# A change to a kernel

A Trainium2 kernel in raw Bass. Each change is traced through the code before it is run; then its result is given, and at the end why.

## The inputs

From the reference program:

~~~python
D_MODEL = 1024
BATCH = 1
SEQ = 512
DEPTH = 2
N_A_LAYERS = DEPTH // 2
N_B_LAYERS = DEPTH - N_A_LAYERS
PLE_DIM = 256
NORM_EPS = 1e-6
DN_HEADS = 8
DN_DK = 128
DN_DV = 128
DN_CONV = 4
DN_CHUNK = 64
DN_QK = DN_HEADS * DN_DK
DN_V = DN_HEADS * DN_DV
DN_IN = 2 * DN_QK + 2 * DN_V + 2 * DN_HEADS
DIL_CONFIGS = ((128, 1), (512, 4), (2048, 16))
N_ATT_GROUPS = len(DIL_CONFIGS)
HEAD_DIM = 128
Q_PER_GROUP = 4
KV_PER_GROUP = 2
Q_REP = Q_PER_GROUP // KV_PER_GROUP
ATT_BLOCK = 128
ALIBI_MAX = 8.0
Q_WIDTH = N_ATT_GROUPS * Q_PER_GROUP * HEAD_DIM
KV_WIDTH = N_ATT_GROUPS * 2 * KV_PER_GROUP * HEAD_DIM
ATT_OUT = Q_PER_GROUP * HEAD_DIM
MOE_GROUPS = 4
MOE_EXPERTS_PER_GROUP = 8
MOE_EXPERTS = MOE_GROUPS * MOE_EXPERTS_PER_GROUP
MOE_TOPK = 2
MOE_HIDDEN = 512
MOE_BLOCK = 128
kernel_name = 'yoco_deltanet_dilated_hmoe'
~~~

## The kernel

This version passes the check below. Parts that the changes do not touch are left out, as marked.

~~~python
from contextlib import ExitStack
import concourse.bass as bass
from concourse import mybir
import numpy as np
F32 = mybir.dt.float32
BF16 = mybir.dt.bfloat16
I32 = mybir.dt.int32
ACT = mybir.ActivationFunctionType
ALU = mybir.AluOpType
AX = mybir.AxisListType
P = 128
D = 1024
SEQ = 512
NT = SEQ // P
DC = D // P
HALF = 512
EPS = 1e-6
PLE = 256
HEADS, DK = 8, 128
CONV = 4
QKV = 3 * HEADS * DK
GROUPS, QPG, KVPG, HD = 3, 4, 2, 128
# ... lines 23 to 44 left out
class Ring:
# ... lines 46 to 52 left out
    def arrived(self, pe, slot, i=0):
        pe.wait_ge(self.landed[slot], (self.takes[slot] + 1 + i) * 16)
# ... lines 55 to 61 left out
def bcast(ap, axis, n):
    shape = list(ap.shape)
    shape.insert(axis, n)
    return ap.unsqueeze(axis).to_broadcast(shape)
PIECES, SLOTS_IN_RING = 6, 10
TURN = 5
GATE = 0
# ... lines 69 to 78 left out
    for m, (w, chunks) in enumerate(((k.w1, DC), (k.w3, DC), (k.w2, FC))):
# ... lines 80 to 85 left out
def prefetch_experts(sp, k, layer, slots=range(RING)):
# ... lines 87 to 96 left out
def gate(k, layer, half):
# ... lines 98 to 103 left out
def norm_semaphores(k, tag):
    s = Net()
    (s.ss, s.ss_odd, s.var, s.std, s.rstd, s.xn, s.xn_odd, s.turned, s.xnT, s.xnT_odd) = (
        k.sem(f"{tag}_{name}") for name in
        ("ss", "ss_odd", "var", "std", "rstd", "xn", "xn_odd", "turned", "xnT", "xnT_odd"))
    return s
def norm_chunk(pe, s, c):
    pe.wait_ge(s.xnT_odd if c % 2 else s.xnT, c // 2 + 1)
# ... lines 112 to 119 left out
def norm_scalar_rows(act, k, s, arrived=None, tiles=range(0, NT, 2)):
    for t in tiles:
        if arrived:
            act.wait_ge(*arrived[t])
        act.activation(k.xn[:, t, :], k.H[:, t, :], ACT.Square, accum_out=k.ss[:, t:t + 1]).then_inc(s.ss, 1)
    act.wait_ge(s.var, 1)
    act.activation(k.std[:, :], k.var[:, :], ACT.Sqrt).then_inc(s.std, 1)
    act.wait_ge(s.rstd, 1)
    for t in range(1, NT, 2):
        act.activation(k.xn[:, t, :], k.H[:, t, :], ACT.Copy, scale=k.rstd[:, t:t + 1]).then_inc(s.xn_odd, 1)
def load_sqrt_table(act, k):
    act.activation(k.scrap[:, :], k.eps, ACT.Sqrt)
# ... lines 132 to 138 left out
def norm_vector_rows(dve, k, s, arrived=None, tiles=range(1, NT, 2)):
    for t in tiles:
        if arrived:
            dve.wait_ge(*arrived[t])
        dve.tensor_tensor_reduce(k.xn[:, t, :], k.H[:, t, :], k.H[:, t, :], 1.0, 0.0, ALU.mult, ALU.add,
                                 accum_out=k.ss[:, t:t + 1]).then_inc(s.ss_odd, 1)
    dve.wait_ge(s.ss_odd, len(tiles))
    dve.wait_ge(s.ss, NT - len(tiles))
    dve.tensor_scalar(k.var[:, :], k.ss[:, :], 1.0 / D, EPS, ALU.mult, ALU.add).then_inc(s.var, 1)
    dve.wait_ge(s.std, 1)
    dve.reciprocal(k.rstd[:, :], k.std[:, :]).then_inc(s.rstd, 1)
    dve.wait_ge(s.rstd, 1)
    for t in range(0, NT, 2):
        dve.tensor_scalar(k.xn[:, t, :], k.H[:, t, :], k.rstd[:, t:t + 1], None, ALU.mult).then_inc(s.xn, 1)
def squares_scalar(act, k, s, t):
    act.activation(k.xn[:, t, :], k.H[:, t, :], ACT.Square, accum_out=k.ss[:, t:t + 1]).then_inc(s.ss, 1)
def squares_vector(dve, k, s, t):
    dve.tensor_tensor_reduce(k.xn[:, t, :], k.H[:, t, :], k.H[:, t, :], 1.0, 0.0, ALU.mult, ALU.add,
                             accum_out=k.ss[:, t:t + 1]).then_inc(s.ss_odd, 1)
# ... lines 158 to 180 left out
def norm_tensor(pe, k, s, fresh=True, chunks=range(DC), banks=DC):
    for t in range(NT):
        if fresh:
            pe.wait_ge(s.xn_odd if t % 2 else s.xn, t // 2 + 1)
        for c in chunks:
            if t == 0 and c >= banks:
                norm_chunk(pe, s, c - banks)
            last = pe.transpose(k.bank[c % banks][:, t * P:(t + 1) * P], k.xn[:, t, c::DC], k.ident)
            if t == NT - 1:
                last.then_inc(s.turned, 1)
def gate_semaphores(k):
    g = norm_semaphores(k, "dg")
# ... lines 193 to 207 left out
        last = pe.matmul(k.bank[2 + j][part_of(j), :], k.w_ab[:, c, :], k.xnT[:, c, :], start=(c < PARTS),
                         stop=(c >= DC - PARTS), skip_group_check=True)
# ... lines 210 to 215 left out
        last = pe.matmul(k.bank[2][:, t * 2 * HEADS:(t + 1) * 2 * HEADS], k.by_gate[:, t * P:(t + 1) * P], k.folded[:, :],
                         start=True, stop=True)
    last.then_inc(g.ab, 1)
def gates_pool(pool, k, g):
# ... lines 220 to 222 left out
    for j in range(1, PARTS):
        if j > 1:
            pool.wait_ge(g.folds, j - 1)
        pool.tensor_tensor(k.folded[:, :], first, k.ident[:, part_of(j)], ALU.add).then_inc(g.folds, 1)
        first = k.folded[:, :]
def gates_sums(pe, k, g):
# ... lines 229 to 231 left out
    pe.matmul(k.bank[3][:, NT * HEADS:2 * NT * HEADS], k.ones, glog, start=True, stop=True).then_inc(g.sums, 1)
def gates_scalar(act, k, g):
# ... lines 234 to 236 left out
    act.activation(k.consts_b[:, 0, :], k.ones, ACT.Copy).then_inc(g.cb, 1)
    act.activation(k.consts_b[:, 1, :], k.before, ACT.Copy).then_inc(g.cb, 1)
    act.wait_ge(g.parts, 1)
    act.wait_ge(g.cleared, 1)
    for j in range(1, PARTS, 2):
        act.activation(k.by_gate[part_of(j), :], k.bank[2 + j][part_of(j), :], ACT.Copy).then_inc(g.part_odd, 1)
# ... lines 243 to 245 left out
    act.activation(k.beta[:, :, :], ab[:, :, 0:HEADS], ACT.Exp, scale=-1.0).then_inc(g.eb, 1)
    act.activation(k.sp[:, :, :], k.sp[:, :, :], ACT.Exp, scale=-1.0).then_inc(g.es, 1)
    act.wait_ge(g.es, 1)
    act.activation(k.sp[:, :, :], k.sp[:, :, :], ACT.Ln, bias=1.0).then_inc(g.ln, 1)
    act.wait_ge(g.sums, 1)
# ... lines 251 to 335 left out
def delta(k, loads, following):
# ... lines 337 to 339 left out
    R = k.R
    bank = k.bank
# ... lines 342 to 347 left out
    with nc_block(k) as block:
        @block.tensor
        def _(pe):
# ... lines 351 to 398 left out
            def keys(h, rest):
# ... lines 400 to 422 left out
                last.then_inc(s.turned, 1)
# ... lines 424 to 522 left out
        def _(dve):
            def conv(x, out, at, arrived, stepped, finished):
                which, h = at
                tap = lambda n: k.conv_w[:, which, h * CONV + n:h * CONV + n + 1]
                dve.wait_ge(*arrived)
# ... lines 528 to 539 left out
            def decays(h):
                dve.tensor_copy(k.glogB[:, :, :], bcast(head_of(k.glog, h), 2, P)).then_inc(s.gB, 1)
            def keys(h):
# ... lines 543 to 567 left out
                dve.tensor_tensor(L, L, bcast(head_of(k.beta, h), 2, P), ALU.mult).then_inc(s.L, 1)
# ... lines 569 to 571 left out
                dve.tensor_tensor(A, A, bcast(k.upto, 1, NT), ALU.mult).then_inc(s.A, 1)
# ... lines 573 to 575 left out
            def tokens(h):
# ... lines 577 to 595 left out
            def recur(h):
# ... lines 597 to 615 left out
                for t in range(NT - 1):
# ... lines 617 to 620 left out
                    else:
                        dve.wait_ge(s.St, 3 * h + t)
                        dve.scalar_tensor_tensor(new, old, head_of(k.eGlast, h)[:, t:t + 1], tile(bank[4], t),
                                                 ALU.mult, ALU.add).then_inc(s.St, 1)
# ... lines 625 to 641 left out
            for u in range(2 * NT):
                dve.wait_ge(done, u + 1)
                out = k.H[:, u % NT, u // NT * HALF:(u // NT + 1) * HALF]
                dve.tensor_tensor(out, out, bank[OUT_BANKS[u]][:, :], ALU.add).then_inc(added, 1)
        @block.scalar
        def _(act):
            def silu_qk(h):
                if h >= 2:
                    act.wait_ge(s.qg, h - 1)
                    act.wait_ge(s.turned, h - 1)
# ... lines 652 to 654 left out
                for j in range(2):
                    act.wait_ge(s.sil, 2 * h + j + 1)
                    act.activation(k.sqr[:, j, :], k.qk[:, h % 2, j, :], ACT.Square).then_inc(s.sq, 1)
# ... lines 658 to 665 left out
            def keys(h):
                for j in range(2):
                    act.wait_ge(s.ssq, 2 * h + j + 1)
                    act.activation(k.rnorm[:, j, :], bank[(2, 7)[j]][:, :], ACT.Ln, bias=k.eps[:, 0:1]).then_inc(s.ln, 1)
                for j in range(2):
                    act.wait_ge(s.ln, 2 * h + j + 1)
                    act.activation(k.rnorm[:, j, :], k.rnorm[:, j, :], ACT.Exp, scale=-0.5).then_inc(s.rn, 1)
                act.wait_ge(s.clip, 2 * h + 1)
                act.activation(k.L[:, h, :, :], k.L[:, h, :, :], ACT.Exp, scale=-1.0).then_inc(s.dec, 1)
# ... lines 675 to 682 left out
                act.wait_ge(s.turned, h + 1)
                act.activation(k.kt[:, h, :, :], four(bank[6][:, :]), ACT.Copy).then_inc(s.kt, 1)
            def root(h):
                act.wait_ge(s.oss, h + 1)
                act.activation(k.rnorm[:, 2, :], bank[2][:, :], ACT.Ln, bias=k.eps[:, 0:1],
                               scale=1.0 / DK).then_inc(s.ln_o, 1)
                act.wait_ge(s.ln_o, h + 1)
                act.activation(k.rnorm[:, 2, :], k.rnorm[:, 2, :], ACT.Exp, scale=-0.5).then_inc(s.rn_o, 1)
            def recur(h):
# ... lines 692 to 694 left out
                act.activation(k.nWT[:, :], bank[6][:, :], ACT.Copy, scale=-1.0).then_inc(s.nW, 1)
                for t in range(NT):
                    act.wait_ge(s.u, 4 * h + t + 1)
                    act.activation(k.us[:, t, :], tile(bank[3], t), ACT.Copy).then_inc(s.us, 1)
                act.wait_ge(s.o, h + 1)
                act.activation(k.osq[:, :], bank[7][:, :], ACT.Square).then_inc(s.osq, 1)
# ... lines 701 to 719 left out
        def _(sp):
            per = P // BLOCK
            def weights(h, what):
                landed = (s.qk_landed, s.vz_landed)[what]
                if h >= 2:
                    sp.wait_ge((s.proj_qk, s.proj_vz)[what], 2 * (h - 1))
                dst, src = load_half_head(k, h, what)
                sp.dma_start(dst, src).then_inc(landed[h % 2], 16)
# ... lines 728 to 753 left out
            def w_out(n):
                sp.wait_ge(*((s.proj_qk, 2 * HEADS) if n == 0 else (s.proj_vz, 2 * HEADS)))
                sp.dma_start(R.flat(n).rearrange("p (h n) -> p h n", h=HEADS),
                             k.w_out[:, :, n * HALF:(n + 1) * HALF]).then_inc(R.landed[n], 16)
# ... lines 758 to 786 left out
def feature_semaphores(k, tag):
    s = norm_semaphores(k, tag)
    (s.proj, s.sq, s.sums, s.ln, s.rn, s.out, s.scaled, s.vproj, s.v, s.xh, s.xh_odd, s.xq) = (
        k.sem(f"{tag}_{name}") for name in
        ("proj", "sq", "sums", "ln", "rn", "out", "scaled", "vproj", "v", "xh", "xh_odd", "xq"))
    return s
def attend_semaphores(k):
    s = Net()
    (s.S, s.biased, s.peak, s.exp, s.inv, s.prob, s.turned, s.PTa, s.PTb, s.O, s.out, s.dist, s.w_out, s.done,
     s.added) = (
        k.sem(f"at_{name}") for name in
        ("S", "biased", "peak", "exp", "inv", "prob", "turned", "PTa", "PTb", "O", "out", "dist", "w_out", "done",
         "added"))
    return s
def square(act, k, s, n, bank):
    act.wait_ge(s.proj, n + 1)
    if n >= 2:
        act.wait_ge(s.sums, n - 1)
    act.activation(k.sqr[:, n % 2, :], bank[:, :], ACT.Square).then_inc(s.sq, 1)
def root(act, k, s, n, bank):
    act.wait_ge(s.sums, n + 1)
    if n >= 2:
        act.wait_ge(s.out, n - 1)
    act.activation(k.rnorm[:, n % 2, :], bank[:, :], ACT.Ln, bias=k.eps, scale=1.0 / HD).then_inc(s.ln, 1)
    act.wait_ge(s.ln, n + 1)
    act.activation(k.rnorm[:, n % 2, :], k.rnorm[:, n % 2, :], ACT.Exp, scale=-0.5).then_inc(s.rn, 1)
# ... lines 813 to 820 left out
        out, bank, rnorm = in_residues(out), residues(bank[:, :]), residues(rnorm)
    else:
        bank = bank[:, :]
    dve.scalar_tensor_tensor(out, bank, gain, rnorm, ALU.mult, ALU.mult).then_inc(s.out, 1)
class Keys:
    def __init__(self, k, s):
        self.k, self.s = k, s
        self.heads = GROUPS * KVPG
    def weights(self, g):
        return self.k.R.flat(3 + g).rearrange("p (c n) -> p c n", c=DC)
    def units(self):
# ... lines 832 to 861 stand in the diff
                                     stop=(c == DC - 1))
                else:
                    last = pe.matmul(bank[6 + n % 2][:, 0:KVPG * HD], k.xnT[:, c, d * P:(d + 1) * P], w[:, 0, c, :],
                                     start=(c == 0), stop=(c == DC - 1))
# ... lines 866 to 893 stand in the diff
        for n, (strided, d) in enumerate(self.units()):
            dve.wait_ge(s.vproj, n + 1)
            if strided:
                dve.tensor_copy(k.V[:, 1:, d, :],
                                bank[6 + n % 2][:, :].rearrange("p (g n) -> p g n", g=2)).then_inc(s.v, 1)
            else:
                dve.tensor_copy(k.V[:, 0, d, :], bank[6 + n % 2][:, 0:KVPG * HD]).then_inc(s.v, 1)
def attention(k, load_out, following):
    kv, q, s = feature_semaphores(k, "kf"), feature_semaphores(k, "qf"), attend_semaphores(k)
    keys = Keys(k, kv)
    bank, R = k.bank, k.R
# ... lines 905 to 918 left out
    with nc_block(k) as block:
        @block.tensor
        def _(pe):
            def sums(n):
                pe.wait_ge(q.sq, n + 1)
                wait(pe, q.ln, n)
                pe.matmul(bank[SUMS][:, :], k.ones, k.sqr[:, n % 2, :], start=True, stop=True).then_inc(q.sums, 1)
            def project(n, chunks):
                g, qh = n % GROUPS, n // GROUPS
                w = R.flat(g).rearrange("p (c n) -> p c n", c=DC)[:, :, qh * HD:(qh + 1) * HD]
                if chunks[0] == 0:
                    if n < GROUPS:
                        R.arrived(pe, g)
                    if n >= 3:
                        pe.wait_ge(q.out, n - 2 if n < 5 else n - 1)
                for c in chunks:
                    if n == 0:
                        pe.wait_ge(kv.xq, c + 1)
                    if n == 2 and c == 0:
                        pe.wait_ge(kv.v, 2 * NT)
                    last = pe.matmul(bank_of(n)[:, :], w[:, c, :], k.xhT[:, c, :], start=(c == 0), stop=(c == DC - 1))
                    if c == DC - 1:
                        last.then_inc(q.proj, 1)
                    if n and c == 1:
                        sums(n - 1)
# ... lines 944 to 951 left out
            def scores(b):
                qh, d = blocks[b]
                head, tokens = qh // 2, slice(d * P, (d + 1) * P)
# ... lines 955 to 961 left out
            def turn(b):
# ... lines 963 to 966 left out
                last.then_inc(s.turned, 1)
            def combine(b):
# ... lines 969 to 973 left out
                for n in range(6):
                    v = k.V[:, 0, n] if n < 4 else k.V[:, n - 3, d]
                    weights = k.PTa[:, n * P:(n + 1) * P] if n < 4 else k.PTb[:, (n - 4) * P:(n - 3) * P]
# ... lines 977 to 983 left out
            pe.wait_ge(kv.out, keys.heads)
# ... lines 985 to 1022 left out
        def _(dve):
            def scaled(n):
                scaled_head(dve, k, q, n, k.qT[:, head_of_query(n), :], bank_of(n), gain_of(n), True)
            def biased(b):
# ... lines 1027 to 1029 left out
                if b >= 2:
                    dve.wait_ge(s.turned, b - 1)
# ... lines 1032 to 1042 left out
            def normalise(b):
                dve.wait_ge(s.exp, b + 1)
                dve.reciprocal(k.inv[:, b % 2:b % 2 + 1], k.total[:, b % 2:b % 2 + 1]).then_inc(s.inv, 1)
# ... lines 1046 to 1048 left out
            def add(out_bank, u, times):
# ... lines 1050 to 1054 left out
                dve.tensor_tensor(out, out, out_bank[:, :], ALU.add).then_inc(s.added, 1)
            keys.vector(dve)
            dve.tensor_scalar(k.g_kq[:, 1, :], k.g_kq[:, 1, :], HD ** -0.5, None, ALU.mult).then_inc(q.scaled, 1)
# ... lines 1058 to 1061 left out
            for b in range(-2, NB):
                if 0 <= b + 1 < NB:
                    biased(b + 1)
                if b >= 0:
                    dve.wait_ge(s.turned, b + 1)
# ... lines 1067 to 1078 left out
        def _(act):
            def exps(b):
                act.wait_ge(s.peak, b + 1)
                sc = k.sc[:, b % 2, :]
                act.activation(sc, sc, ACT.Exp, bias=k.peak[:, b % 2:b % 2 + 1],
                               accum_out=k.total[:, b % 2:b % 2 + 1]).then_inc(s.exp, 1)
# ... lines 1085 to 1089 left out
            for b in range(-2, NB):
                if b >= 0:
                    act.wait_ge(s.turned, b + 1)
                    wait(act, s.O, b)
                    act.activation(k.PTa, bank[TURNED][:, :], ACT.Copy).then_inc(s.PTa, 1)
# ... lines 1095 to 1098 left out
                if b >= 0:
                    act.wait_ge(s.O, b + 1)
                    act.activation(k.aoT[:, blocks[b][0], blocks[b][1]::4], bank[OUT][:, 0:P],
                                   ACT.Copy).then_inc(s.out, 1)
# ... lines 1103 to 1110 left out
def route_semaphores(k, layer):
    s = norm_semaphores(k, f"rt{layer}")
    (s.stored, s.tokens, s.logits, s.gdiff, s.gexp, s.ediff, s.eexp, s.chosen, s.ranks, s.most, s.steps, s.places,
     s.parts, s.extra, s.sums, s.cleared, s.both, s.even, s.odd, s.blank, s.p, s.product, s.kept) = (
# ... lines 1115 to 1120 left out
        last = pe.matmul(out[:, :], memory.inputs[:, c, t * P:(t + 1) * P], memory.weights[:, c, :],
                         start=(c == 0), stop=(c == 1))
    return last
def first_half(pe, k, s, tiles):
    for t in tiles:
# ... lines 1126 to 1129 left out
        from_p(pe, k, k.early_p, k.bank[6 + t % 2], t).then_inc(s.product, 1)
def keep_half(act, k, s, tiles):
    for t in tiles:
        act.wait_ge(s.product, t + 1)
        act.activation(k.product[:, t, :], k.bank[6 + t % 2][:, :], ACT.Copy).then_inc(s.kept, 1)
def route_tensor(pe, k, s, layer):
# ... lines 1136 to 1138 left out
        last = pe.matmul(k.bank[c % 2][c % 2 * ODD:c % 2 * ODD + LOGITS, :], k.w_router[:, layer, c, :], k.xnT[:, c, :],
                         start=(c < 2), stop=(c >= DC - 2), skip_group_check=True)
    last.then_inc(s.sums, 1)
# ... lines 1142 to 1156 left out
        last = pe.matmul(out, k.ones_b, k.M[:, u, :], start=(u == 0), stop=(u == NT - 1))
    last.then_inc(s.ranks, 1)
def route_scalar(act, k, s, layer):
# ... lines 1160 to 1166 left out
    act.wait_ge(s.rstd, 1)
    for t in range(1, NT, 2):
        act.activation(k.xn[:, t, :], k.H[:, t, :], ACT.Copy, scale=k.rstd[:, t:t + 1]).then_inc(s.xn_odd, 1)
    act.wait_ge(s.sums, 1)
    act.wait_ge(s.cleared, 1)
    act.activation(k.by_expert[0:LOGITS, :], k.bank[0][0:LOGITS, :], ACT.Copy).then_inc(s.even, 1)
# ... lines 1173 to 1178 left out
def route_vector(dve, k, s, layer):
# ... lines 1180 to 1188 left out
    dve.wait_ge(s.rstd, 1)
    for t in range(0, NT, 2):
        dve.tensor_scalar(k.xn[:, t, :], k.H[:, t, :], k.rstd[:, t:t + 1], None, ALU.mult).then_inc(s.xn, 1)
    dve.wait_ge(s.sums, 1)
# ... lines 1193 to 1196 left out
    dve.tensor_copy(k.aux[:, :, :, 0:2], bcast(places, 2, PAIRS)).then_inc(s.places, 1)
# ... lines 1198 to 1204 left out
    dve.tensor_tensor(k.gd[:, :, :], gl, bcast(k.gm[:, :], 2, MG), ALU.subtract).then_inc(s.gdiff, 1)
# ... lines 1206 to 1224 left out
    dve.tensor_tensor(k.M[:, :, :], k.oh1[:, :, :], k.oh2[:, :, :], ALU.add).then_inc(s.chosen, 1)
# ... lines 1226 to 1230 left out
def route_pool(pool, k, s):
    pool.memset(k.by_expert[32:ODD, :], 0.0).then_inc(s.cleared, 1)
    pool.wait_ge(s.cleared, 1)
    pool.tensor_tensor(k.both[:, :], k.ident[:, 0:LOGITS], k.ident[:, ODD:ODD + LOGITS], ALU.add).then_inc(s.both, 1)
    pool.memset(k.xg[:, :], 0.0).then_inc(s.blank, 1)
def weigh_tokens(dve, k, s):
# ... lines 1237 to 1247 left out
    weights = k.Wt[:, :, :].rearrange("p t (q e) -> p t q e", e=2)
# ... lines 1249 to 1251 left out
    dve.tensor_tensor(parts[:, :, :, :, 2], weights, parts[:, :, :, :, 1], ALU.subtract).then_inc(s.parts, 1)
# ... lines 1253 to 1260 left out
def store_rows(sp, k, s, layer):
    sp.dma_start(k.token[:, :], k.tokens).then_inc(s.tokens, 16)
    for t in range(NT):
        sp.wait_ge(s.xn_odd if t % 2 else s.xn, t // 2 + 1)
        sp.dma_start(k.rows[layer][t * P:(t + 1) * P, :], k.xn[:, t, :]).then_inc(s.stored, 16)
# ... lines 1266 to 1275 left out
def build_slots(dve, k, s, pair, i, alone=False):
# ... lines 1277 to 1281 left out
    dve.tensor_tensor(
        k.slot1h[:, :, :].rearrange("p t (e n) -> p t e n", e=2), bcast(ranks, 3, SLOTS),
        bcast(bcast(k.iota, 1, 2), 1, NT), ALU.is_equal).then_inc(s.slots, 1)
    dve.wait_ge(s.slots, i + 1)
    dve.tensor_scalar(ranks, ranks, float(SLOTS), None, ALU.subtract).then_inc(s.shift, 1)
def identify_tokens(pe, k, s, pair, i, alone=False):
    pe.wait_ge(s.slots, i + 1)
    if not alone:
        wait(pe, s.xT, 2 * i)
    for t in range(NT):
        last = pe.matmul(k.bank[4][:, 0:2], k.slot1h[:, t, :],
                         k.aux[:, t, bass.ds(pair, 1), 0:2].rearrange("p q s -> p (q s)"),
                         start=(t == 0), stop=(t == NT - 1))
# ... lines 1295 to 1297 left out
        last = pe.matmul(k.bank[5][:, 0:6], k.slot1h[:, t, :],
                         k.aux[:, t, bass.ds(pair, 1), 2:8].rearrange("p q s -> p (q s)"),
                         start=(t == 0), stop=(t == NT - 1))
    last.then_inc(s.weighed, 1)
def place_slots(dve, k, s, pair, i, alone=False):
    dve.wait_ge(s.ids, i + 1)
    held = k.held[:, bass.ds(pair, 1)]
    dve.tensor_reduce(held, k.bank[4][:, 0:2], AX.X, ALU.add).then_inc(s.held, 1)
    dve.wait_ge(s.held, i + 1)
    if not alone:
        wait(dve, s.xg, 16 * i)
    dve.tensor_scalar(k.index[:, :], held, float(ABSENT), None, ALU.add).then_inc(s.index, 1)
# ... lines 1310 to 1313 left out
        last = dve.tensor_reduce(k.slot_weight[half, bass.ds(pair, 1)], k.bank[5][half, 3 * e:3 * e + 3], AX.X, ALU.add)
    last.then_inc(s.weight, 1)
def fetch_rows(pool, k, s, layer, i, alone=False):
# ... lines 1317 to 1320 left out
    pool.indirect_dma_start(
        out=k.xg[:, :], out_offset=None, in_=k.rows[layer][:, :],
        in_offset=bass.IndirectOffsetOnAxis(ap=k.index[:, 0:1], axis=0),
        bounds_check=SEQ - 1, oob_is_err=False).then_inc(s.xg, 16)
def turn_rows(pe, k, s, i, half):
    if half == 0:
        pe.wait_ge(s.xg, 16 * (i + 1))
# ... lines 1328 to 1330 left out
        last = pe.transpose(k.bank[4 + half][:, c * P:(c + 1) * P], k.xg[:, 4 * half + c::DC], k.ident)
    last.then_inc(s.xturned, 1)
def evacuate_rows(dve, k, s, layer, i, half):
    dve.wait_ge(s.xturned, 2 * i + half + 1)
    gain = k.g_ffn[:, layer, 4 * half:4 * half + 4]
    dve.tensor_tensor(k.xT[:, 4 * half:4 * half + 4, :],
                      k.bank[4 + half][:, :].rearrange("p (c n) -> p c n", c=4),
                      bcast(gain, 2, P), ALU.mult).then_inc(s.xT, 1)
# ... lines 1339 to 1342 left out
def halves_of(k, n):
    y = k.y[:, n * HALF:(n + 1) * HALF]
    low = k.y[:, n * HALF:n * HALF + HALF // 2].bitcast(BF16)
# ... lines 1346 to 1354 left out
def split_results(dve, k, s, i):
# ... lines 1356 to 1359 left out
    for n in range(2):
        y, parts = halves_of(k, n)
        dve.wait_ge(s.mid, 2 * i + n + 1)
        dve.tensor_tensor(parts[2], y, parts[1], ALU.subtract).then_inc(s.low, 1)
def add_results(dve, k, s, i, js):
    for j in js:
# ... lines 1366 to 1368 left out
        dve.tensor_tensor(out, out, k.bank[6 + j % 2][:, :], ALU.add).then_inc(s.added, 1)
def add_last(dve, k, s, i):
    for m in range(2 * NT):
# ... lines 1372 to 1374 left out
        dve.tensor_tensor(out, out, k.bank[m % 4][:, :], ALU.add).then_inc(s.added, 1)
def spread_last(pe, k, s, i):
    pe.wait_ge(s.Sb, i + 1)
    for m in range(2 * NT):
        t, n = m // 2, m % 2
        if m < 2:
            pe.wait_ge(s.low, 2 * i + n + 1)
# ... lines 1382 to 1386 left out
def spread(pe, k, s, i, js, alone=False):
    for j in js:
        n, t = j // NT, j % NT
        if j == js[0]:
            pe.wait_ge(s.Sb, i + 1)
            pe.wait_ge(s.low, 2 * i + n + 1)
# ... lines 1393 to 1410 left out
        last = pe.transpose(k.bank[0][:, c * P:(c + 1) * P], k.h[:, c::FC], k.ident)
    last.then_inc(s.hidden_turned, 1)
def expert_down(pe, k, s, i, memory, arrived, alone=False):
# ... lines 1414 to 1430 left out
def expert_scalar(act, k, s, i, alone=False):
    before = (lambda sem, value: None) if alone else (lambda sem, value: wait(act, sem, value))
# ... lines 1433 to 1436 left out
    act.activation(k.hT[:, :, :], k.bank[0][:, :].rearrange("p (c n) -> p c n", c=FC), ACT.Copy).then_inc(s.hT, 1)
# ... lines 1438 to 1440 left out
    for n in range(2):
        y, parts = halves_of(k, n)
        act.wait_ge(s.yps, 2 * i + n + 1)
        act.activation(y, k.bank[2 + n][:, :], ACT.Copy, scale=k.weight_now[:, 0:1]).then_inc(s.y, 1)
        act.wait_ge(s.y, 2 * i + n + 1)
        act.activation(parts[0], y, ACT.Copy).then_inc(s.hi, 1)
    for n in range(2):
        y, parts = halves_of(k, n)
        act.wait_ge(s.rest, 2 * i + n + 1)
        act.activation(parts[1], y, ACT.Copy).then_inc(s.mid, 1)
# ... lines 1451 to 1453 left out
def experts_tensor(pe, k, s, r, layer):
    R = k.R
    landed = landed_counts(k, layer)
    def pair(j, q, first=False, last=False):
        i = TURN * j + q
        memory = lambda m: slot_memory(k, piece_slot(q, m)[0])
        def arrived(m):
            slot, time = piece_slot(q, m)
            sem, base = landed[slot]
            pe.wait_ge(sem, j * (16 * TURN * PIECES // SLOTS_IN_RING) + (base + 16 * (time + 1)))
# ... lines 1464 to 1466 left out
        pe.wait_ge(s.xT, 2 * i + 1)
        expert_up(pe, k, 0, 0, memory, k.bank[0], s.half0, arrived)
        pe.wait_ge(s.xT, 2 * i + 2)
# ... lines 1470 to 1504 left out
    pair(turns, 0, last=True)
    for slot in range(RING):
        R.takes[slot] += pieces_in_slot(slot)
        R.free[slot] = ended(s, SLOTS_IN_RING * (pieces_in_slot(slot) - 1) + slot)
def experts_vector(dve, k, s, r, layer):
# ... lines 1510 to 1536 left out
    dve.wait_ge(r.tokens, 16)
# ... lines 1538 to 1556 left out
def experts_loads(sp, k, s, r, layer):
# ... lines 1558 to 1577 left out
    sp.wait_ge(s.xg, 16)
# ... lines 1579 to 1590 left out
def more_experts(eng, k, s, r, layer, body, first=None, then=None):
# ... lines 1592 to 1604 left out
def more_tensor(pe, k, s, i, pair):
# ... lines 1606 to 1610 left out
    pe.wait_ge(s.xT, 2 * i + 2)
# ... lines 1612 to 1618 left out
    spread(pe, k, s, i, range(NT), alone=True)
# ... lines 1620 to 1632 left out
    dve.sem_inc(s.done, 1)
def embed_semaphores(k, layer):
    s = norm_semaphores(k, f"pe{layer}")
    (s.gate, s.sig, s.prod, s.sum, s.p, s.gates, s.settled) = (
        k.sem(f"pe{layer}_{name}") for name in ("gate", "sig", "prod", "sum", "p", "gates", "settled"))
    return s
# ... lines 1639 to 1670 stand in the diff
    for j in range(2 * NT):
# ... lines 1672 to 1698 stand in the diff
    with nc_block(k) as block:
        @block.tensor
        def _(pe):
            route_tensor(pe, k, r, layer)
            experts_tensor(pe, k, s, r, layer)
            s.gate_landed = (k.R.landed[GATE], (k.R.takes[GATE] + 1) * 16)
            pe.wait_ge(e.p, 16 * 2)
            second_half(pe, k, (0, 1))
            spread_last(pe, k, s, PAIRS - 1)
            pe.wait_ge(s.added, 8 * (PAIRS - 1))
            second_half(pe, k, (2, 3))
            def again():
# ... lines 1711 to 1717 stand in the diff
            experts_vector(dve, k, s, r, layer)
            dve.wait_ge(s.added, 8 * PAIRS)
            dve.sem_inc(m.done, 1)
            more_experts(dve, k, m, r, layer, lambda i, pair: more_vector(dve, k, m, layer, i, pair))
            dve.sem_inc(e.settled, 1)
            for t in by_vector:
# ... lines 1724 to 1730 stand in the diff
            experts_scalar(act, k, s)
            more_experts(act, k, m, r, layer, lambda i, pair: expert_scalar(act, k, m, i, alone=True),
                         then=lambda: act.activation(k.h[:, 0:1], k.eps, ACT.Sqrt))
            load_sqrt_table(act, k)
            for t in by_scalar:
# ... lines 1736 to 1742 stand in the diff
            experts_fetch(pool, k, s, r, layer)
            more_experts(pool, k, m, r, layer, lambda i, pair: fetch_rows(pool, k, m, layer, i, alone=True))
        @block.sync
        def _(sp):
            def more(slot, src):
                sp.dma_start(of_both(slot_memory(k, slot)), src).then_inc(m.landed, 16)
# ... lines 1749 to 1755 left out
            sp.dma_start(*gate(k, layer, 0)).then_inc(e.gates, 16)
            sp.wait_ge(*ended(s, (PAIRS - 1) * PIECES + GATE))
            sp.dma_start(*gate(k, layer, 1)).then_inc(k.R.landed[GATE], 16)
            more_experts(sp, k, m, r, layer, lambda i, pair: load_expert_pair(k, layer, pair, more),
                         first=lambda: sp.wait_ge(*s.gate_landed),
                         then=lambda: sp.dma_start(*gate(k, layer, 1)).then_inc(m.reloaded, 16))
            if following:
# ... lines 1763 to 1769 stand in the diff
    return k.nc.Block()
def host_distances():
    j = np.arange(P)
    dist = (4 * j[:, None] - np.arange(-3, SEQ)[None, :]).astype(np.float32)
    parts = [np.where((dist >= 0) & (dist <= WINDOW), dist, BIG)]
    steps = j[:, None] - j[None, :]
# ... lines 1776 to 1778 left out
CONSTS = (("ident", P), ("ones", P), ("iota", SLOTS), ("first", EXPERTS), ("eps", 1), ("place", 2 * NT))
TRIANGLES = (("before", P), ("upto", P))
def host_constants():
    i = np.arange(P)
    t = {
        "ident": np.eye(P),
# ... lines 1785 to 1787 left out
        "eps": np.full((P, 1), EPS),
# ... lines 1789 to 1794 left out
def host_tokens():
    return np.ascontiguousarray(np.broadcast_to(np.arange(SEQ, dtype=np.float32)[None, :] - ABSENT, (P, SEQ)))
# ... lines 1797 to 1801 left out
def build(nc, t, out):
    with ExitStack() as ctx:
# ... lines 1804 to 1815 left out
        k.bank = [ctx.enter_context(nc.psum_tensor(f"bank{i}", [P, HALF], F32)) for i in range(8)]
        k.w1, k.w3, k.w2, k.w_heads, k.p_t = (t[name] for name in ("w1", "w3", "w2", "w_heads", "p_t"))
        k.w_gate, k.w_proj, k.tokens = t["w_ple_gate"], t["w_ple_proj"], t["tokens"]
        k.out_t = out[0].rearrange("(t p) d -> p t d", p=P)
        k.ring = sb("ring", [P, RING, 4096])
        k.H = sb("H", [P, NT, D])
        k.ring2 = sb("ring2", [P, 2, 4096])
        k.ring3 = sb("ring3", [P, 2, 4096])
        shared = k.ring3.rearrange("p a n -> p (a n)")
        k.late_p = Net()
        k.late_p.weights, k.late_p.inputs = (
# ... lines 1827 to 1832 stand in the diff
        ends = np.cumsum([n for _, n in CONSTS])
        k.ident, k.ones, k.iota, k.first, k.eps, k.place = (
            k.consts[:, int(end) - n:int(end)] for (_, n), end in zip(CONSTS, ends))
        k.ones_b, k.before_b = k.consts_b[:, 0, :], k.consts_b[:, 1, :]
        k.g_a = sb("g_a", [P, DC])
        k.g_o = sb("g_o", [P, 1])
        k.scrap = sb("scrap", [P, 1])
        k.g_kv = sb("g_kv", [P, DC])
# ... lines 1841 to 1844 left out
        (k.ss, k.var, k.std, k.rstd) = (
            sb(name, [P, NT]) for name in
            ("ss", "var", "std", "rstd"))
# ... lines 1848 to 1851 left out
        k.R = Ring(k.ring, [k.sem(f"landed{i}") for i in range(RING)])
# ... lines 1853 to 1864 left out
        with phase():
# ... lines 1866 to 1897 left out
            def loads(sp, g, weights):
                x = t["x"][0].rearrange("(t p) d -> p t d", p=P)
                for n in range(NT):
                    sp.dma_start(k.H[:, n, :], x[:, n, :]).then_inc(*g.x[n])
# ... lines 1902 to 1948 left out
        for layer in range(2):
            with phase():
# ... lines 1951 to 1958 left out
                k.lg, k.gd, k.gq, k.ge = (
                    k.y[:, at:at + NT * n].rearrange("p (t e) -> p t e", t=NT)
                    for at, n in ((HALF, MG + EXPERTS), (HALF + 256, MG), (HALF + 320, MG), (HALF + 384, MG)))
# ... lines 1962 to 1967 left out
                k.token = sb("token", [P, SEQ])
# ... lines 1969 to 1971 left out
                k.xg = sb("xg", [P, D])
                k.xT = sb("xT", [P, DC, 2 * SLOTS])
                k.sg = sb("sg", [P, 2, HALF])
                k.by_expert, k.both = k.sg[:, 0, :], k.sg[:, 1, 0:LOGITS]
                k.h, k.hT = k.sg[:, 0, :], k.sg[:, 1, :].rearrange("p (c n) -> p c n", c=FC)
                k.Sb = sb("Sb", [P, SEQ], BF16)
                k.yp = sb("yp", [P, 2, D], BF16)
                k.product = sb("product", [P, NT, HALF])
                k.early_p = Net()
                k.early_p.inputs = k.xT[:, :, :].rearrange("p c n -> p (c n)").rearrange("p (c n) -> p c n", c=2)
                k.early_p.weights = k.yp[:, :, :].bitcast(F32)
# ... lines 1983 to 1986 left out
            with phase():
                k.kT = k.ring3[:, 0, 0:3072].rearrange("p (h n) -> p h n", h=GROUPS * KVPG)
                k.V = k.ring3[:, 1, 0:3072].rearrange("p (g t n) -> p g t n", g=GROUPS, t=NT)
                k.qT = sb("qT", [P, GROUPS * QPG, SEQ])
                k.sqr = k.ring3[:, 0, 3072:].rearrange("p (j n) -> p j n", j=2)
                k.rnorm = k.ring3[:, 1, 3072:].rearrange("p (j n) -> p j n", j=2)
                k.PTb = sb("PTb", [P, 2 * P])
                (k.peak, k.total, k.inv) = (
# ... lines 1995 to 2001 stand in the diff
                def load_out(sp, w_out, dist):
                    sp.dma_start(k.dist, t["dist"]).then_inc(dist, 16)
                    sp.dma_start(k.R.flat(3).rearrange("p (h n) -> p h n", h=QPG),
                                 t["b_w_out"][0].rearrange("(h p) n -> p h n", p=P)).then_inc(w_out, 16)
                def prefetch(sp, no_keys, no_values):
# ... lines 2007 to 2015 left out
def kernel(**inputs):
# ... lines 2017 to 2024 left out
    heads = w_in[:, :4 * HEADS * DK].reshape(P, DC, 4, HEADS, DK)
    data["w_heads"] = _np.ascontiguousarray(
        heads.reshape(P, DC, 2, 2, HEADS, DK).transpose(4, 2, 0, 1, 3, 5)).reshape(HEADS, 2, P, 2048)
# ... lines 2028 to 2038 left out
    data["tokens"] = host_tokens()
# ... lines 2040 to 2047 left out
~~~

## The check

Each version is built for the chip and then run in the instruction-level simulator with its race detector on. The run must end, and the outputs must be finite and agree with the reference within bounds. A version can fail by a data race, a semaphore race, a deadlock, NaN or inf, wrong values, a read of memory that it has not written, or a refusal by the build. The simulator fills memory that was never written with NaN and refuses most reads of bytes that still belong to an earlier tile.

## Change 1, to the kernel above

~~~diff
--- before.py
+++ after.py
@@ -832,30 +832,45 @@
         return [(0, d) for d in range(NT)] + [(1, d) for d in range(NT)]
     def tensor(self, pe):
         k, s, bank = self.k, self.s, self.k.bank
-        norm_tensor(pe, k, s)
         def sums(j):
             pe.wait_ge(s.sq, j + 1)
             if j >= 2:
                 pe.wait_ge(s.ln, j - 1)
             pe.matmul(bank[4 + j % 2][:, :], k.ones, k.sqr[:, j % 2, :], start=True, stop=True).then_inc(s.sums, 1)
-        for j in range(self.heads):
+        def project(j, tokens):
+            w = self.weights(j // KVPG)[:, :, j % KVPG * HD:(j % KVPG + 1) * HD]
+            for c in range(DC):
+                last = pe.matmul(bank[j % 4][:, tokens], w[:, c, :], k.xnT[:, c, tokens], start=(c == 0), stop=(c == DC - 1))
+            return last
+        k.R.arrived(pe, 3)
+        for j in range(KVPG):
+            project(j, slice(0, AHEAD * P))
+        pe.wait_ge(s.xn, 1)
+        pe.wait_ge(s.xn_odd, 1)
+        for b in range(2):
+            for c in range(4):
+                last = pe.transpose(bank[6 + b][:, c * P:(c + 1) * P], k.xn_last[:, 4 * b + c::DC], k.ident)
+            last.then_inc(s.turned, 1)
+        pe.wait_ge(s.xnT, 1)
+        pe.wait_ge(s.xnT_odd, 1)
+        for j in range(KVPG):
+            project(j, slice(AHEAD * P, SEQ)).then_inc(s.proj, 1)
+        sums(0)
+        for j in range(KVPG, self.heads):
             if j % KVPG == 0:
                 k.R.arrived(pe, 3 + j // KVPG)
-            w = self.weights(j // KVPG)[:, :, j % KVPG * HD:(j % KVPG + 1) * HD]
             if j >= 4:
                 pe.wait_ge(s.out, j - 3)
-            for c in range(DC):
-                if j == 0:
-                    norm_chunk(pe, s, c)
-                last = pe.matmul(bank[j % 4][:, :], w[:, c, :], k.xnT[:, c, :], start=(c == 0), stop=(c == DC - 1))
-            last.then_inc(s.proj, 1)
-            if j:
-                sums(j - 1)
+            project(j, slice(0, SEQ)).then_inc(s.proj, 1)
+            sums(j - 1)
         sums(self.heads - 1)
         w = k.ring[:, 3:3 + GROUPS, :].rearrange("p g (c n) -> p g c n", c=DC)[:, :, :, KVPG * HD:]
         for n, (strided, d) in enumerate(self.units()):
             if n >= 2:
                 pe.wait_ge(s.v, n - 1)
+            elif n == 0:
+                pe.wait_ge(s.xh, 1)
+                pe.wait_ge(s.xh_odd, 1)
             for c in range(DC):
                 if strided:
                     last = pe.matmul(bank[6 + n % 2][:, :], k.xnT[:, c, d::4], w[:, 1:, c, :], start=(c == 0),
@@ -866,28 +881,41 @@
             last.then_inc(s.vproj, 1)
     def scalar(self, act):
         k, s, bank = self.k, self.s, self.k.bank
-        norm_scalar_rows(act, k, s)
-        for c in range(1, DC, 2):
-            act.wait_ge(s.turned, c + 1)
-            act.activation(k.xhT[:, c, :], bank[c][:, :], ACT.Copy).then_inc(s.xh_odd, 1)
-            act.wait_ge(s.xh_odd, c // 2 + 1)
-            act.activation(k.xnT[:, c, :], k.xhT[:, c, :], ACT.Copy, scale=k.g_kv[:, c:c + 1]).then_inc(s.xnT_odd, 1)
+        act.activation(k.xn_last[:, HALF:], k.H[:, AHEAD, HALF:], ACT.Square, accum_out=k.ss[:, 0:1]).then_inc(s.ss, 1)
+        act.wait_ge(s.var, 1)
+        act.activation(k.std[:, AHEAD:NT], k.var[:, AHEAD:NT], ACT.Sqrt).then_inc(s.std, 1)
+        act.wait_ge(s.rstd, 1)
+        act.activation(k.xn_last[:, 0:HALF], k.H[:, AHEAD, 0:HALF], ACT.Copy, scale=k.rstd[:, AHEAD:NT]).then_inc(s.xn_odd, 1)
+        act.wait_ge(s.turned, 2)
+        for c in range(4):
+            last = act.activation(k.xnT[:, 4 + c, AHEAD * P:], bank[7][:, c * P:(c + 1) * P], ACT.Copy,
+                                  scale=k.g_kv[:, 4 + c:5 + c])
+        last.then_inc(s.xnT_odd, 1)
+        act.activation(k.xhT[:, 4:8, AHEAD * P:], bank[7][:, :].rearrange("p (c n) -> p c n", c=4),
+                       ACT.Copy).then_inc(s.xh_odd, 1)
         for j in range(self.heads):
             square(act, k, s, j, bank[j % 4])
             if j:
                 root(act, k, s, j - 1, bank[4 + (j - 1) % 2])
         root(act, k, s, self.heads - 1, bank[4 + (self.heads - 1) % 2])
-        act.wait_ge(s.xnT, DC // 2)
+        act.wait_ge(s.xh, 1)
+        act.wait_ge(s.xh_odd, 1)
         for c in range(DC):
             act.activation(k.xhT[:, c, :], k.xhT[:, c, :], ACT.Copy, scale=k.g_b[:, c:c + 1]).then_inc(s.xq, 1)
     def vector(self, dve):
         k, s, bank = self.k, self.s, self.k.bank
-        norm_vector_rows(dve, k, s)
-        for c in range(0, DC, 2):
-            dve.wait_ge(s.turned, DC if c == DC - 2 else c + 1)
-            dve.tensor_copy(k.xhT[:, c, :], bank[c][:, :]).then_inc(s.xh, 1)
-            dve.wait_ge(s.xh, c // 2 + 1)
-            dve.tensor_scalar(k.xnT[:, c, :], k.xhT[:, c, :], k.g_kv[:, c:c + 1], None, ALU.mult).then_inc(s.xnT, 1)
+        dve.wait_ge(s.ss, 1)
+        dve.tensor_tensor(k.ss[:, AHEAD:NT], k.ss[:, AHEAD:NT], k.ss[:, 0:1], ALU.add).then_inc(s.ss_odd, 1)
+        dve.wait_ge(s.ss_odd, 1)
+        dve.tensor_scalar(k.var[:, AHEAD:NT], k.ss[:, AHEAD:NT], 1.0 / D, EPS, ALU.mult, ALU.add).then_inc(s.var, 1)
+        dve.wait_ge(s.std, 1)
+        dve.reciprocal(k.rstd[:, AHEAD:NT], k.std[:, AHEAD:NT]).then_inc(s.rstd, 1)
+        dve.wait_ge(s.rstd, 1)
+        dve.tensor_scalar(k.xn_last[:, HALF:], k.H[:, AHEAD, HALF:], k.rstd[:, AHEAD:NT], None, ALU.mult).then_inc(s.xn, 1)
+        dve.wait_ge(s.turned, 1)
+        low = bank[6][:, :].rearrange("p (c n) -> p c n", c=4)
+        dve.tensor_tensor(k.xnT[:, 0:4, AHEAD * P:], low, bcast(k.g_kv[:, 0:4], 2, P), ALU.mult).then_inc(s.xnT, 1)
+        dve.tensor_copy(k.xhT[:, 0:4, AHEAD * P:], low).then_inc(s.xh, 1)
         for j in range(self.heads):
             g = j // KVPG
             scaled_head(dve, k, s, j, k.kT[:, j, :], bank[j % 4], k.g_kq[:, 0, g:g + 1], g > 0)
@@ -1639,32 +1667,81 @@
 def second_half(pe, k, tiles):
     for t in tiles:
         from_p(pe, k, k.late_p, k.bank[4 + t], t)
-def embed_tensor(pe, k, s):
+AHEAD = NT - 1
+def rows_ahead(k, t):
+    return (k.xg[:, :], k.xT[:, :, :].rearrange("p c n -> p (c n)"), k.y[:, :])[t]
+def turn_ahead(pe, k, a, chunks):
+    if chunks[0] == 0:
+        pe.wait_ge(a.xn, 2)
+        pe.wait_ge(a.xn_odd, 1)
+    for c in chunks:
+        if c >= 4:
+            pe.wait_ge(a.xnT_odd if c % 2 else a.xnT, c // 2 - 1)
+        for t in range(AHEAD):
+            last = pe.transpose(k.bank[2 + c % 4][:, t * P:(t + 1) * P], rows_ahead(k, t)[:, c::DC], k.ident)
+        last.then_inc(a.turned, 1)
+def ahead_scalar(act, k, s, a, j):
+    t = j // 2
+    if j % 2 and t < AHEAD:
+        if t == AHEAD - 1:
+            load_sqrt_table(act, k)
+        act.wait_ge(s.sum, j + 1)
+        act.activation(rows_ahead(k, t), k.H[:, t, :], ACT.Square, accum_out=k.ss[:, t:t + 1]).then_inc(a.ss, 1)
+        if t == AHEAD - 1:
+            act.wait_ge(a.var, 1)
+            act.activation(k.std[:, 0:AHEAD], k.var[:, 0:AHEAD], ACT.Sqrt).then_inc(a.std, 1)
+            act.wait_ge(a.rstd, 1)
+            act.activation(rows_ahead(k, 1), k.H[:, 1, :], ACT.Copy, scale=k.rstd[:, 1:2]).then_inc(a.xn_odd, 1)
+            act.activation(k.scrap[:, :], k.eps, ACT.Sigmoid)
+    if j == 2 * AHEAD:
+        act.wait_ge(s.sum, j + 1)
+        act.activation(k.product[:, 0, :], k.H[:, AHEAD, 0:HALF], ACT.Square, accum_out=k.ss[:, AHEAD:NT]).then_inc(a.ss, 1)
+        for c in range(1, DC, 2):
+            act.wait_ge(a.turned, c + 1)
+            act.activation(k.xhT[:, c, 0:AHEAD * P], k.bank[2 + c % 4][:, 0:AHEAD * P], ACT.Copy).then_inc(a.xnT_odd, 1)
+            act.wait_ge(a.xnT_odd, c // 2 + 1)
+            act.activation(k.xnT[:, c, 0:AHEAD * P], k.xhT[:, c, 0:AHEAD * P], ACT.Copy, scale=k.g_kv[:, c:c + 1])
+def ahead_vector(dve, k, s, a, j):
+    if j == 2 * AHEAD - 1:
+        dve.wait_ge(a.ss, AHEAD)
+        dve.tensor_scalar(k.var[:, 0:AHEAD], k.ss[:, 0:AHEAD], 1.0 / D, EPS, ALU.mult, ALU.add).then_inc(a.var, 1)
+        dve.wait_ge(a.std, 1)
+        dve.reciprocal(k.rstd[:, 0:AHEAD], k.std[:, 0:AHEAD]).then_inc(a.rstd, 1)
+        dve.wait_ge(a.rstd, 1)
+        for t in range(0, AHEAD, 2):
+            dve.tensor_scalar(rows_ahead(k, t), k.H[:, t, :], k.rstd[:, t:t + 1], None, ALU.mult).then_inc(a.xn, 1)
+    if j == 2 * AHEAD:
+        for c in range(0, DC, 2):
+            dve.wait_ge(a.turned, c + 1)
+            dve.tensor_copy(k.xhT[:, c, 0:AHEAD * P], k.bank[2 + c % 4][:, 0:AHEAD * P]).then_inc(a.xnT, 1)
+            dve.wait_ge(a.xnT, c // 2 + 1)
+            dve.tensor_scalar(k.xnT[:, c, 0:AHEAD * P], k.xhT[:, c, 0:AHEAD * P], k.g_kv[:, c:c + 1], None, ALU.mult)
+def embed_tensor(pe, k, s, a):
     R = k.R
     pe.wait_ge(s.settled, 1)
     turn_residual(pe, k, s, 4)
-    norm_chunk(pe, s, DC - 4)
-    norm_chunk(pe, s, DC - 3)
-    for n in range(2):
-        if n == 0:
+    for j in range(2 * NT):
+        t, n = j // 2, j % 2
+        if j == 0:
             pe.wait_ge(s.gates, 16)
+            norm_chunk(pe, s, DC - 4)
+        elif j == 1:
+            R.arrived(pe, GATE)
         else:
-            R.arrived(pe, GATE)
+            pe.wait_ge(s.prod, j - 1)
         w = (k.ring3[:, 0, :], R.flat(GATE))[n].rearrange("p (c n) -> p c n", c=DC)
-        for t in range(NT):
-            j = n * NT + t
-            if j >= 4:
-                pe.wait_ge(s.prod, j - 3)
-            for c in range(DC):
-                if j < 4 and c == 0:
-                    norm_chunk(pe, s, (DC - 4 + j) % DC)
-                if j == 0:
-                    norm_chunk(pe, s, c)
-                last = pe.matmul(k.bank[j % 4][:, :], k.xnT[:, c, t * P:(t + 1) * P], w[:, c, :],
-                                 start=(c == 0), stop=(c == DC - 1))
-            last.then_inc(s.gate, 1)
+        for c in range(DC):
+            if j == 0:
+                norm_chunk(pe, s, c)
+            if a and j == 2 * NT - 1 and c == DC // 2:
+                turn_ahead(pe, k, a, range(DC // 2, DC))
+            last = pe.matmul(k.bank[j % 2][:, :], k.xnT[:, c, t * P:(t + 1) * P], w[:, c, :],
+                             start=(c == 0), stop=(c == DC - 1))
+        last.then_inc(s.gate, 1)
+        if a and j == 2 * AHEAD:
+            turn_ahead(pe, k, a, range(DC // 2))
     R.taken(GATE, s.gate, 2 * NT)
-def embed_scalar(act, k, s, layer):
+def embed_scalar(act, k, s, a, layer):
     for c in range(1, DC, 2):
         raw_chunk_scalar(act, k, s, c, k.g_ple[:, layer, :], 4)
     act.wait_ge(s.rstd, 1)
@@ -1672,27 +1749,32 @@
         act.wait_ge(s.gate, j + 1)
         if j >= 2:
             act.wait_ge(s.sum, j - 1)
-        act.activation(k.sg[:, j % 2, :], k.bank[j % 4][:, :], ACT.Sigmoid,
-                       scale=k.rstd[:, j % NT:j % NT + 1]).then_inc(s.sig, 1)
+        act.activation(k.sg[:, j % 2, :], k.bank[j % 2][:, :], ACT.Sigmoid,
+                       scale=k.rstd[:, j // 2:j // 2 + 1]).then_inc(s.sig, 1)
+        if a:
+            ahead_scalar(act, k, s, a, j)
     if layer == 0:
         load_sqrt_table(act, k)
-def embed_vector(dve, k, s, r, layer):
+def embed_vector(dve, k, s, r, a, layer):
     for c in range(0, DC, 2):
         raw_chunk_vector(dve, k, s, c, k.g_ple[:, layer, :], 4)
     dve.wait_ge(r.kept, NT)
     for j in range(2 * NT):
-        n, t = j // NT, j % NT
+        t, n = j // 2, j % 2
         dve.wait_ge(s.sig, j + 1)
         product = k.bank[4 + t][:, :] if n else k.product[:, t, :]
         dve.tensor_tensor(k.sg[:, j % 2, :], k.sg[:, j % 2, :], product, ALU.mult).then_inc(s.prod, 1)
         dve.wait_ge(s.prod, j + 1)
         out = k.H[:, t, n * HALF:(n + 1) * HALF]
         dve.tensor_tensor(out, out, k.sg[:, j % 2, :], ALU.add).then_inc(s.sum, 1)
+        if a:
+            ahead_vector(dve, k, s, a, j)
 def feed_forward(k, layer, following):
     r = route_semaphores(k, layer)
     s = expert_semaphores(k, f"mx{layer}")
     m = more_semaphores(k, layer)
     e = embed_semaphores(k, layer)
+    a = norm_semaphores(k, "ahead") if layer == 0 else None
     s.frees = (s.half0, s.h1, s.half2, s.h3, s.half4, s.yps)
     settled = [(s.added, 8 * (PAIRS - 1) + 2 * (t + 1)) for t in range(NT)]
     by_scalar, by_vector = (0, 1, 2), (3,)
@@ -1711,7 +1793,7 @@
                 pe.wait_ge(m.reloaded, 16)
                 second_half(pe, k, range(NT))
             more_experts(pe, k, m, r, layer, lambda i, pair: more_tensor(pe, k, m, i, pair), then=again)
-            embed_tensor(pe, k, e)
+            embed_tensor(pe, k, e, a)
         @block.vector
         def _(dve):
             route_vector(dve, k, r, layer)
@@ -1724,7 +1806,7 @@
                 squares_vector(dve, k, e, t)
             variance(dve, k, e, len(by_scalar), len(by_vector))
             inverse_deviation(dve, k, e)
-            embed_vector(dve, k, e, r, layer)
+            embed_vector(dve, k, e, r, a, layer)
         @block.scalar
         def _(act):
             route_scalar(act, k, r, layer)
@@ -1736,7 +1818,7 @@
                 act.wait_ge(*settled[t])
                 squares_scalar(act, k, e, t)
             deviation(act, k, e)
-            embed_scalar(act, k, e, layer)
+            embed_scalar(act, k, e, a, layer)
         @block.gpsimd
         def _(pool):
             route_pool(pool, k, r)
@@ -1763,7 +1845,7 @@
                 following(sp)
             else:
                 for t in range(NT):
-                    sp.wait_ge(e.sum, NT + t + 1)
+                    sp.wait_ge(e.sum, 2 * (t + 1))
                     sp.dma_start(k.out_t[:, t, :], k.H[:, t, :]).then_inc(k.s_out, 16)
                 sp.wait_ge(k.s_out, 16 * NT)
 def nc_block(k):
@@ -1827,6 +1909,7 @@
             k.ring3[:, 1, at:at + 1024].rearrange("p (c n) -> p c n", c=2) for at in (0, 1024))
         k.xnT = k.ring2[:, 0, :].rearrange("p (c n) -> p c n", c=DC)
         k.xn = k.ring2[:, 1, :].rearrange("p (t d) -> p t d", t=NT)
+        k.xhT = k.ring2[:, 1, :].rearrange("p (c n) -> p c n", c=DC)
         k.rows = [nc.dram_tensor(f"rows{layer}", (SEQ, D), F32, kind="Internal").ap() for layer in range(2)]
         k.consts = sb("consts", [P, sum(n for _, n in CONSTS)])
         k.consts_b = sb("consts_b", [P, 2, P], BF16)
@@ -1995,7 +2078,7 @@
                     sb(name, [P, 2]) for name in
                     ("peak", "total", "inv"))
                 k.dist = k.R.flat(5, NDIST)
-                k.xhT = k.ring2[:, 1, :].rearrange("p (c n) -> p c n", c=DC)
+                k.xn_last = k.ring3[:, 0, 3072:]
                 k.aoT = k.ring2[:, 0, 0:QPG * SEQ].rearrange("p (h n) -> p h n", h=QPG)
                 k.PTa = k.ring2[:, 0, 4096 - SEQ:]
                 k.sc = k.ring2[:, 0, QPG * SEQ:QPG * SEQ + 2 * NSCORE].rearrange("p (b n) -> p b n", b=2)
~~~

### Trace

1. Hunks in order.
   - `Keys.tensor`: key projection split at token 384 (banks 0 and 1), `xn_last` transposed into banks 6 and 7, `sums(0)` moved, waits on `xh` and `xh_odd` added.
   - `Keys.scalar` and `Keys.vector`: the norm covers row tile 3 only. Touches `ss`, `var`, `std`, `rstd`, `xn_last`, `xnT`, `xhT`.
   - `embed_*`: gate loop becomes tile-major over banks 0 and 1. The `ahead` functions use `xg`, `xT`, `y`, banks 2 to 5, `xnT`, `xhT` and semaphores `a`.
   - `feed_forward`: passes `a` (layer 0 only), and the output store waits on `2 * (t + 1)`.
   - `build`: `xhT` becomes global, `xn_last` sits at `ring3[:, 0, 3072:]`.

2. Does the gate loop reuse banks safely? At j=0 PE waits for chunk 4, the last reader of bank 0, then for every chunk as c runs. By j=1 the readers of banks 1, 2 and 3 are finished too. At j>=2, `pe.wait_ge(s.prod, j - 1)` means products 0..j-2 are done, so sigmoid j-2 has read bank j%2. For j=2 it is prod 1, for j=7 prod 6. The second gate half is awaited at j=1 by `R.arrived(pe, GATE)`, and `taken` still counts 8.

3. Do the products match? With t=j//2, odd j reads `bank[4 + t]`: j=1 bank 4, j=3 bank 5, j=5 bank 6, j=7 bank 7. Scale `rstd[:, j // 2:...]` agrees with t. The store waits 2, 4, 6, 8, exactly both halves of each tile.

4. Ahead statistics. At j=1, 3, 5 ACT waits for sum 2, 4, 6 and squares tiles 0, 1, 2 into `xg`, `xT`, `y`; `a.ss` reaches 3. DVE at j=5 waits for 3, writes `var[:, 0:3]`, then waits `a.std`, writes `rstd[:, 0:3]`. Can that rewrite hit a sigmoid still reading? Sigmoid 5 precedes sum 6, which ACT awaited before its square; sigmoids 6 and 7 read column 3 only. The old `ss`, `var` and `std` were consumed before `act.wait_ge(s.rstd, 1)` let ACT proceed.

5. Are the scratch rows free? PE starts the embed after `s.settled`, and gate 1 follows it, so the experts' use of `xg`, `xT` and `y` is over by sum 2. `early_p.inputs` lies in `xT`, and DVE waits `r.kept` before the first product. Widths: `xg` is D; `xT` is 8 times `2 * SLOTS` = 128, since evacuation matches [P, 4, 128], so 1024. `y` has two HALF pieces in `halves_of`; its allocation is left out.
   DVE's rewrite of rows 0 and 2 follows `a.ss`; ACT's rewrite of row 1 follows `a.rstd`, which follows `a.ss`.

6. Does the chain deadlock? PE issues gate 6, then in `turn_ahead` waits for `a.xn` 2 and `a.xn_odd` 1. These need only sum 6 and each other's j=5 work, hence only gates 0 to 5. Chunks 0..3 go to banks 2, 3, 4, 5. DVE copies c=0 on turned 1, c=2 on turned 3; ACT c=1 on turned 2, c=3 on turned 4, both after their j=6 part.
   PE at j=7 needs prod 6, computes c=0..3, then chunk 4 needs `xnT` 1, chunk 5 `xnT_odd` 1, chunks 6 and 7 need 2. All come from copies of chunks 0..3. Then c=4 on DVE gets turned 5, c=6 gets 7; ACT gets 6 and 8. Gate 8 follows, and sigmoid 7 afterwards. No circle appears.

7. PSUM in that interval: banks 4 and 5 were read by the products of j=1 and 3, and DVE's `a.xn` comes after them. Bank 2 is rewritten by chunk 4 only after the c=0 copy completed. Gate 7's group stays open in bank 1 while transposes write banks 2 to 5; by the Trainium skill on PSUM, a first matmul clears bits only in its own bank, so the open sum survives.

8. Can the new `xnT[:, c, 0:384]` trample gate operands? Gates 6 and 7 read tokens 384:512. Gates 0 to 5 ended before sum 6, and both writers have passed sum 7. `xhT` covers `xn`, whose use here is the square scratch, finished before `rstd`. The j=6 square writes `product[:, 0, :]`, last read at j=0, and reads `H[:, 3, 0:HALF]` after sum 7. `ss[:, 3:4]` is outside the `0:AHEAD` reads.

9. `g_kv` is now read one block earlier. It is allocated beside `g_a` and `g_o`, at the top of `build`; its load is left out, so the ordering cannot be checked from printed lines.

10. Across the block boundary: attention reads the early `xnT` and `xhT` with no semaphore, and the last `xnT` writes carry no increment. The earlier norm likewise read `H` with no wait on `e.sum`, so the block end is what must order them; its body is not printed.

11. Tile 3 norm. ACT squares the upper half into `ss[:, 0:1]`; DVE adds it to `ss[:, 3]`, waits `ss_odd`, and gives `var[:, 3]` over the full D. `std`, `rstd` and both halves of `xn_last` follow their semaphores. DVE overwrites `xn_last[:, HALF:]` after `s.ss`, so after ACT's scratch write. PE waits for both halves, transposes `4 * b + c::DC` (128 columns each). The bytes are also `sqr`: the first square waits proj 1, later on the PE queue than the transposes, and the Trainium skill has matmuls finish in program order.

12. Split projection: does the second `start=True` in banks 0 and 1 harm columns 0:384? The skill's PSUM page says bits are cleared but data not; the first groups are complete and the second writes columns 384:512 only. Values stand for the readers.
    Evacuation: DVE reads bank 6 for chunks 0..3, ACT reads bank 7 for 4..7. `tensor_tensor` has one PSUM input, legal. ACT signals only the fourth write, and its queue is strict FIFO.

13. Later users: V unit 0 waits `xh` and `xh_odd`, so banks 6 and 7 are both released before units 0 and 1. `sums(0)` comes after proj 2; the loop then does arrivals 4 and 5 at j=2 and 4, with `s.out` 1 and 2 at j=4, 5. Square 2 needs sums 1, which PE issues before projecting j=2. The in-place `g_b` scaling waits both copies, and `xnT` no longer derives from `xhT` in this block. Left-out SP lines might wait on a reduced `kv` count; none printed does.

14. Weighing: no printed line gives a fault. The riskiest new access is the early overwrite of `xnT` beside gate 7, closed by the disjoint token slices and `act.wait_ge(s.sum, j + 1)`. What remains open is the `g_kv` load and hidden waits on changed counts. The forecast is a pass.

Verdict before the run: it passes the check (chance of passing: 79 in 100).

### Result

The version passed the check. It also gave the right result on a Trainium2 chip.

## Why change 1 passed

A near version failed with a data race:

~~~text
PsumBankConflict: PSUM bank conflict (core 0): Activation READ(bank2) and the earlier DVE READ(bank2) both use PSUM bank 2, partitions 0-31, and nothing orders them: the earlier instruction is DVE instruction #787 and engine Activation is only synchronized with DVE instructions through #786.
[cut]
~~~

From that version to this one (the hunks that bear on the fault; 2 others are left out):

~~~diff
--- before.py
+++ after.py
@@ -852,5 +852,6 @@
                 last = pe.transpose(bank[6 + b][:, c * P:(c + 1) * P], k.xn_last[:, 4 * b + c::DC], k.ident)
             last.then_inc(s.turned, 1)
-        pe.wait_ge(s.xnT, 2)
+        pe.wait_ge(s.xnT, 1)
+        pe.wait_ge(s.xnT_odd, 1)
         for j in range(KVPG):
             project(j, slice(AHEAD * P, SEQ)).then_inc(s.proj, 1)
@@ -885,8 +887,11 @@
         act.wait_ge(s.rstd, 1)
         act.activation(k.xn_last[:, 0:HALF], k.H[:, AHEAD, 0:HALF], ACT.Copy, scale=k.rstd[:, AHEAD:NT]).then_inc(s.xn_odd, 1)
-        for b in range(2):
-            act.wait_ge(s.turned, b + 1)
-            act.activation(k.xhT[:, 4 * b:4 * b + 4, AHEAD * P:], bank[6 + b][:, :].rearrange("p (c n) -> p c n", c=4),
-                           ACT.Copy).then_inc(s.xh, 1)
+        act.wait_ge(s.turned, 2)
+        for c in range(4):
+            last = act.activation(k.xnT[:, 4 + c, AHEAD * P:], bank[7][:, c * P:(c + 1) * P], ACT.Copy,
+                                  scale=k.g_kv[:, 4 + c:5 + c])
+        last.then_inc(s.xnT_odd, 1)
+        act.activation(k.xhT[:, 4:8, AHEAD * P:], bank[7][:, :].rearrange("p (c n) -> p c n", c=4),
+                       ACT.Copy).then_inc(s.xh_odd, 1)
         for j in range(self.heads):
             square(act, k, s, j, bank[j % 4])
@@ -907,8 +913,8 @@
         dve.wait_ge(s.rstd, 1)
         dve.tensor_scalar(k.xn_last[:, HALF:], k.H[:, AHEAD, HALF:], k.rstd[:, AHEAD:NT], None, ALU.mult).then_inc(s.xn, 1)
-        for b in range(2):
-            dve.wait_ge(s.turned, b + 1)
-            dve.tensor_tensor(k.xnT[:, 4 * b:4 * b + 4, AHEAD * P:], bank[6 + b][:, :].rearrange("p (c n) -> p c n", c=4),
-                              bcast(k.g_kv[:, 4 * b:4 * b + 4], 2, P), ALU.mult).then_inc(s.xnT, 1)
+        dve.wait_ge(s.turned, 1)
+        low = bank[6][:, :].rearrange("p (c n) -> p c n", c=4)
+        dve.tensor_tensor(k.xnT[:, 0:4, AHEAD * P:], low, bcast(k.g_kv[:, 0:4], 2, P), ALU.mult).then_inc(s.xnT, 1)
+        dve.tensor_copy(k.xhT[:, 0:4, AHEAD * P:], low).then_inc(s.xh, 1)
         for j in range(self.heads):
             g = j // KVPG
@@ -1671,6 +1677,5 @@
     for c in chunks:
         if c >= 4:
-            pe.wait_ge(a.xnT, c - 3)
-            pe.wait_ge(a.xnT_odd, c - 3)
+            pe.wait_ge(a.xnT_odd if c % 2 else a.xnT, c // 2 - 1)
         for t in range(AHEAD):
             last = pe.transpose(k.bank[2 + c % 4][:, t * P:(t + 1) * P], rows_ahead(k, t)[:, c::DC], k.ident)
@@ -1692,7 +1697,9 @@
         act.wait_ge(s.sum, j + 1)
         act.activation(k.product[:, 0, :], k.H[:, AHEAD, 0:HALF], ACT.Square, accum_out=k.ss[:, AHEAD:NT]).then_inc(a.ss, 1)
-        for c in range(DC):
+        for c in range(1, DC, 2):
             act.wait_ge(a.turned, c + 1)
             act.activation(k.xhT[:, c, 0:AHEAD * P], k.bank[2 + c % 4][:, 0:AHEAD * P], ACT.Copy).then_inc(a.xnT_odd, 1)
+            act.wait_ge(a.xnT_odd, c // 2 + 1)
+            act.activation(k.xnT[:, c, 0:AHEAD * P], k.xhT[:, c, 0:AHEAD * P], ACT.Copy, scale=k.g_kv[:, c:c + 1])
 def ahead_vector(dve, k, s, a, j):
     if j == 2 * AHEAD - 1:
@@ -1705,8 +1712,9 @@
             dve.tensor_scalar(rows_ahead(k, t), k.H[:, t, :], k.rstd[:, t:t + 1], None, ALU.mult).then_inc(a.xn, 1)
     if j == 2 * AHEAD:
-        for c in range(DC):
+        for c in range(0, DC, 2):
             dve.wait_ge(a.turned, c + 1)
-            dve.tensor_scalar(k.xnT[:, c, 0:AHEAD * P], k.bank[2 + c % 4][:, 0:AHEAD * P], k.g_kv[:, c:c + 1], None,
-                              ALU.mult).then_inc(a.xnT, 1)
+            dve.tensor_copy(k.xhT[:, c, 0:AHEAD * P], k.bank[2 + c % 4][:, 0:AHEAD * P]).then_inc(a.xnT, 1)
+            dve.wait_ge(a.xnT, c // 2 + 1)
+            dve.tensor_scalar(k.xnT[:, c, 0:AHEAD * P], k.xhT[:, c, 0:AHEAD * P], k.g_kv[:, c:c + 1], None, ALU.mult)
 def embed_tensor(pe, k, s, a):
     R = k.R
~~~

It could most easily have broken where Activation and DVE empty the same transposed PSUM banks. In this version each bank has one reading engine at a time. In the ahead part DVE takes even chunks (`range(0, DC, 2)`, banks 2 and 4) and Activation odd ones (`range(1, DC, 2)`, banks 3 and 5); each engine copies its bank to `xhT` once and then scales `xhT`, not the bank, into `xnT`. For tile 3, DVE reads only bank 6 (`low`) and Activation only bank 7. Reuse of a bank is held by `pe.wait_ge(a.xnT_odd if c % 2 else a.xnT, c // 2 - 1)`.

In the near version both engines ran `for c in range(DC)` over `k.bank[2 + c % 4]`, each gated only by `a.turned`, so nothing ordered them. The message names Activation and DVE reads of bank 2, and of the lines that differ only these read bank 2. Which chunk collided is not printed. The same shape stood in banks 6 and 7; a conflict there was not run.

The rule comes from the message and the PSUM page alike: two engines must not access one bank and quadrant together, two reads included. The near version would thus likely have harmed a chip run; that was not run.

The trace in hindsight. Steps 6, 7 and 12 decided it. Step 12 gave the split outright, "DVE reads bank 6 for chunks 0..3, ACT reads bank 7 for 4..7"; step 6 gave the even and odd chunks to DVE and ACT. Neither stated the rule that two readers of one bank conflict, so the risk was closed without being named. Step 14 instead ranked the early `xnT` overwrite as riskiest; that closes too. Steps 9, 10 and 13 rested on left-out lines: the `g_kv` load, the block end, and hidden waits on changed counts. The pass settles all three for the simulator.

To carry over. When evacuation of transposed PSUM banks is divided between the Scalar and Vector engines, check that each bank has a single reading engine between two refills, or that something orders the two engines' reads, because two unordered reads of one bank conflict as well.
